# A change to a kernel

A Trainium2 kernel in raw Bass. Each change is traced through the code before it is run; then its result is given, and at the end why.

## The inputs

From the reference program:

~~~python
D_MODEL = 1024
BATCH = 1
SEQ = 512
DEPTH = 1
N_HEADS = 16
HEAD_DIM = 64
N_KV = 4
HPG = N_HEADS // N_KV
ATTN_DIM = N_HEADS * HEAD_DIM
KV_DIM = N_KV * HEAD_DIM
CMP_BLOCK = 32
CMP_STRIDE = 16
CMP_HIDDEN = 256
SEL_BLOCK = 64
N_SEL = 16
WINDOW = 512
Q_BLOCK = 128
FORCE_BONUS = 1e4
LRU_WIDTH = 1024
LRU_BLOCKS = 16
LRU_BW = LRU_WIDTH // LRU_BLOCKS
CONV_W = 4
LRU_C = 8.0
D_FF = -(-8 * D_MODEL // 768) * 256
IN_DIM = ATTN_DIM + 6 * KV_DIM + 3 * N_HEADS + 2 * LRU_WIDTH + 2 * D_MODEL
EPS = 1e-6
DEPTH_2 = 2
CHUNK = 64
QBLK = 128
POOL_WIDTH = D_MODEL
POOL_GROUPS = 4
POOL_GROUP = POOL_WIDTH // POOL_GROUPS
POOL_WINDOWS = (2, 4, 8, 16)
DIFF_QK_DIM = 128
DIFF_V_DIM = 2 * DIFF_QK_DIM
DIFF_HEADS = D_MODEL // DIFF_V_DIM
DIFF_QK_WIDTH = DIFF_HEADS * 2 * DIFF_QK_DIM
DIFF_V_WIDTH = DIFF_HEADS * DIFF_V_DIM
ROT_DIM = DIFF_QK_DIM // 4
ROPE_THETA = 500000.0
N_BRANCHES = 2
IN_WIDTH = POOL_WIDTH + 2 * DIFF_QK_WIDTH + DIFF_V_WIDTH + N_BRANCHES * D_MODEL
def setup_inputs(seed=0):
    out = dict(first_inputs(seed))
    for name, value in second_inputs(seed + 1).items():
        if name != "x":
            out[name + "_2"] = value
    return out
def setup_inputs(seed=0):
    import zlib
    import numpy as np
    out = dict(_drawn_inputs(seed))
    spreads = {}
    factors = {'norm1_g': 4.325,
     'q_norm_g': 8.0,
     'k_norm_g': 8.0,
     'cmp_pos_k': 8.0,
     'cmp_b1_k': 8.0,
     'cmp_b2_k': 21.795,
     'cmp_b1_v': 23.353,
     'cmp_b2_v': 8.0,
     'lru_ba': 8.0,
     'lru_bi': 8.0,
     'norm2_g': 3.099,
     'norm1_g_2': 2.991,
     'q_norm_g_2': 7.037,
     'k_norm_g_2': 6.734,
     'lam_k1_2': 3.096,
     'subln_g_2': 35.154,
     'pool_scale_2': 5.596,
     'norm2_g_2': 3.45}
    for name, (base, spread) in spreads.items():
        noise = np.random.default_rng([zlib.crc32(name.encode()), seed]).standard_normal(out[name].shape)
        drawn = base * np.exp(spread * noise) if base else spread * noise
        out[name] = __import__('jax').numpy.asarray(drawn.astype(out[name].dtype))
    for name, factor in factors.items():
        out[name] = (out[name] * factor).astype(out[name].dtype)
    return out
~~~

## The kernel

This version passes the check below. Parts that the changes do not touch are left out, as marked.

~~~python
from contextlib import ExitStack
import numpy as np
import concourse.bass as bass
from concourse import mybir
F32 = mybir.dt.float32
F32R = mybir.dt.float32r
ALU = mybir.AluOpType
ACT = mybir.ActivationFunctionType
AX = mybir.AxisListType
P = 128
T = 512
TT = T // P
D = 1024
KT = D // P
EPS = 1e-6
HEADS, HD, GROUPS = 16, 64, 4
# ... lines 17 to 21 left out
LAYERS = 2
# ... lines 23 to 25 left out
C_KV, C_CMP, C_Q, C_LRU, C_MIX, C_WO, C_GU, C_DN, C_B2 = np.cumsum(
# ... lines 27 to 30 left out
T_IN, T_KV, T_CMP, T_Q, T_LRU, T_MIX, T_WO, T_GU, T_DN, T_B2 = np.cumsum(
# ... lines 32 to 34 left out
CONST = {}
_at = 0
for _name, _n in (("ident", P), ("ones", P), ("blk", P), ("dist", T), ("cdist", TT * 32),
                  ("cmask", TT * 32), ("slope", HEADS), ("edge", 32), ("lam", 4),
                  ("cos", T), ("sin", T), ("chunk", T)):
# ... lines 40 to 45 stand in the diff
_at = 0
for _name, _n in (("n1", KT), ("n2", KT), ("cw", 4 * KT), ("cb", KT), ("ba", KT), ("bi", KT),
                  ("lam", KT), ("b1k", 2), ("b1v", 2), ("qg", 1), ("kg", 3), ("b2k", 1),
                  ("posk", 16), ("posv", 16)):
    PAR[_name] = slice(_at, _at + _n)
    _at += _n
PAR_N = _at
PAR2 = {}
# ... lines 54 to 56 left out
    PAR2[_name] = slice(_at, _at + _n)
    _at += _n
PAR2_N = _at
# ... lines 60 to 81 left out
    at = CONST["edge"].start
# ... lines 83 to 92 left out
        self.sem, self.names = sem, {x: i for i, x in enumerate(names)}
    def at(self, n, name=None):
        return n * len(self.names) + (len(self.names) if name is None else self.names[name] + 1)
# ... lines 96 to 105 left out
P_DMAS = 37
G_DMAS = 6
def build(nc, a, out):
    with ExitStack() as ctx:
# ... lines 110 to 118 left out
        def sem(name):
            return ctx.enter_context(nc.semaphore(name))
        def steps(name, each):
            return Steps(sem(name), each)
        xT = keep(KT, T)
# ... lines 124 to 126 left out
        con = keep(CONST_2)
        par = keep(PAR_N)
        par2 = keep((LAYERS + 1) * PAR2_N)
        lay = keep(PAR2_N + KT)
        c_rs = keep(T)
        acc_at = top[0]
        acc = keep(T)
        sq = keep(2, T)
# ... lines 135 to 148 left out
        pl = Plan()
        attnT = pl(2, KT, T, dt=F32R)
        after_attn = pl.at
        kn = pl(2, 2, 2, T, dt=F32R)
        vtok = pl(2, 2, TT, GROUPS * HD, dt=F32R)
        kc = pl(2, P, dt=F32R)
        vc = pl(2, 2, P, dt=F32R)
        gates = pl(TT, 3 * HEADS)
# ... lines 157 to 160 left out
        bias = pl(2, T)
# ... lines 162 to 168 left out
        pl = Plan()
        kvraw = pl(12, T)
        gwraw = pl(KT, 48)
        gw = pl(2, KT, 48, dt=F32R)
        w2raw = pl(2, 2, P)
        hidc = pl(2, P)
        kcraw = pl(P)
        assert pl.at <= after_attn
        pl = Plan(before_pair)
# ... lines 178 to 184 stand in the diff
        vcraw2 = pl(GROUPS, HD)
        b2v = pl(HD)
        pl = Plan()
# ... lines 188 to 193 stand in the diff
        bd = pl(2, 2, P, dt=F32R)
        lx = pl(T + 3)
        xc = pl(T)
# ... lines 197 to 202 left out
        pl = Plan()
# ... lines 204 to 215 left out
        pl = Plan(before_qk2)
# ... lines 217 to 222 left out
        pl = Plan(after_a2)
        poolT = pl(KT, T)
        pl = Plan()
        yout = pl(TT, D)
        pl = Plan()
# ... lines 228 to 233 left out
        psA = pb("psA", 2, T)
        psS = pb("psS", 2, T)
        psT = pb("psT", 3, T)
        psO = pb("psO", T)
        ident, ones, blk = con[:, CONST["ident"]], con[:, CONST["ones"]], con[:, CONST["blk"]]
        wload = [sem(f"weights_loaded{s}") for s in range(RAW)]
# ... lines 240 to 249 stand in the diff
        su_dve = steps("setup_vector", ["one"])
        res_act = steps("residual_scalar", ["hi", "square"])
        res_dve = steps("residual_vector", ["lo", "sum"])
        nm_pe = steps("norm_sums", ["sum"])
        nm_act = steps("norm_scalar", ["log", "root", "root2"])
        nm_dve = steps("norm_vector", ["newton", "scale", "zero"])
        hn_act = steps("headnorm_scalar", ["square", "log", "root", "root2", "hi"])
        hn_pe = steps("headnorm_sums", ["sum"])
        hn_dve = steps("headnorm_vector", ["newton", "scale", "apply", "lo"])
        cg_dve = steps("small_split_vector", ["gw_hi", "gw_lo", "w2_hi", "w2_lo", "gates"])
        cg_pe = steps("gate_products", ["gates", "transposed"])
        cg_act = steps("gate_sigmoid", ["all"])
        e_dve0 = steps("blocks_zeroed", ["zero", "hi_k", "lo_k", "hi_v", "lo_v"])
        e_act = steps("blocks_scalar", ["hi", "even", "odd"])
        e_dve = steps("blocks_vector", ["lo", "even", "odd"])
        ch_dve = steps("hidden_bias", ["bias"])
        ch_act = steps("hidden_scalar", ["gelu", "hi"])
        vt_pe = steps("values_transposed", ["all"])
        vt_act = steps("values_hi", ["all"])
        vt_dve = steps("values_lo", ["all"])
        kv_pe = steps("compressed_kv", ["all"])
        kv_dve = steps("compressed_vector", ["k", "v", "v_hi0", "v_hi1", "v_lo0", "v_moved", "v_lo1"])
        pad_dve = steps("padding_zeroed", ["vc", "qz0", "ptc0", "qz1", "ptc1"])
# ... lines 273 to 277 left out
        b_dve = steps("biases", ["head0", "head1", "compressed0", "compressed1"])
# ... lines 279 to 331 left out
        def hi_f(x):
            return x.bitcast(F32)
# ... lines 334 to 341 left out
        w_in, w_in2 = a["w_in"][0], a["w_in_2"]
# ... lines 343 to 347 left out
        def _(sp):
            def load(c, s, parts, dst=None, settle=False):
                if not isinstance(c, int) or c >= RAW:
                    sp.wait_ge(wsplit.sem, wsplit.at(c - RAW))
# ... lines 352 to 354 left out
                for lo, hi, src in parts:
                    sp.dma_start(slot[:, lo:hi, :] if dst is None else dst(slot, lo), src).then_inc(wload[s], 16)
            def stage(c0, n, parts, per=RAW, dst=None):
# ... lines 358 to 364 stand in the diff
            def to_half(slot, b):
# ... lines 366 to 371 stand in the diff
                w1 = a[name][0].rearrange("l d f -> (l d) f")
                for s in range(4):
                    half = w1[(s % 2) * D:(s % 2 + 1) * D, :]
                    load(C_CMP + 4 * kv + s, s, col_tile(half, KT, (s // 2) * P))
# ... lines 376 to 431 left out
        def tail_pe(pe, chunk, free, proj, norm, c0, t0, src, k, n, ff):
# ... lines 433 to 442 left out
            with pe.Fori(0, 4) as i:
                for m in range(2):
                    free(t1 + i * 2 + m)
                    for q in range(3):
                        s = 3 * m + q
# ... lines 448 to 458 stand in the diff
                for kt in kts:
                    i = three(psA[:, n % 2, :], lambda h: wsp[:, n % 2, h, kt, :], lambda h: xg[:, h, kt, :], kt == 0, kt == KT - 1, True)
                if kts[-1] == KT - 1:
                    i.then_inc(used.sem, 1)
            def query_sums(n):
                pe.wait_ge(qs_act.sem, qs_act.at(n))
                mm(psA[:, (n + 1) % 2, :], blk, h_sq[:, :], start=True, stop=True).then_inc(q_pe.sem, 1)
            def scores(U, xs):
                n, hd, br = U // 4, U % 4 // 2, U % 2
                if U % 4 == 0 and 0 in xs:
                    pe.wait_ge(q_dve.sem, q_dve.at(n))
                for x in xs:
                    qt = TT - 1 - x
                    if x >= 2:
                        pe.wait_ge(um_dve.sem, um_dve.at(U, f"max{x - 2}"))
                    elif U % 4 == 2 or U == 1:
                        pe.wait_ge(cm_dve.sem, cm_dve.at(n, "add")) if U > 1 else pe.wait_ge(um_dve.sem, um_dve.at(0, f"max{x + 2}"))
                    elif U:
                        pe.wait_ge(um_dve.sem, um_dve.at(U - 1, f"max{x + 2}"))
                    w = P * (qt + 1)
                    three(psS[:, x % 2, 0:w], lambda h: qz[:, hd, h, qt * P:(qt + 1) * P],
                          lambda h: kn[:, br, n // 4, h, 0:w], True, True).then_inc(us_pe.sem, 1)
# ... lines 481 to 507 left out
            def c_transposes(n):
                pe.wait_ge(cp_dve.sem, cp_dve.at(n))
                if n < 7:
                    pe.wait_ge(q_dve.sem, q_dve.at(n + 1, "newton"))
# ... lines 512 to 515 left out
            def c_values(n, hd):
                pe.wait_ge(cl_dve.sem, cl_dve.at(n))
# ... lines 518 to 527 stand in the diff
                transposes(U)
                scores(U + 2, x4)
                if not last:
# ... lines 531 to 553 left out
        def _(pe):
            mm = nc.tensor.matmul
            def chunk(c, s, dst, rhs, kts=KT, first=True, last=True):
                pe.wait_ge(wsplit.sem, wsplit.at(c))
                w = wsp[:, s % SPLIT]
                for kt in range(kts):
                    for n, (wh, xh) in enumerate(((0, 0), (0, 1), (1, 0))):
                        i = mm(dst, w[:, wh, kt, :], rhs(xh, kt), start=first and kt == 0 and n == 0,
                               stop=last and kt == kts - 1 and n == 2)
                i.then_inc(used.sem, 1)
            def free(t):
                pe.wait_ge(drained.sem, drained.at(t - 2))
# ... lines 566 to 570 left out
            def three(dst, lh, rh, start=False, stop=False, skip=False):
                for n, (x, y) in enumerate(((0, 0), (0, 1), (1, 0))):
                    i = mm(dst, lh(x), rh(y), start=start and n == 0, stop=stop and n == 2, skip_group_check=skip)
                return i
            def norm(k, n):
                pe.wait_ge(res_dve.sem, res_dve.at(n))
                mm(psO[:, :], ones, acc[:, :], start=True, stop=True).then_inc(nm_pe.sem, 1)
            def headnorm(n, sums, w=T):
                pe.wait_ge(hn_act.sem, hn_act.at(n, "square"))
                mm(psO[:, 0:w], sums, h_sq[:, 0:w], start=True, stop=True).then_inc(hn_pe.sem, 1)
            def headnorm2(n, x, after=True):
                if x and after:
                    pe.wait_ge(h2_dve.sem, h2_dve.at(n * 4 + (x - 1), "newton"))
# ... lines 584 to 607 left out
            def products2(n):
                pe.wait_ge(a2_dve.sem, a2_dve.at(n, "lo"))
                for d in range(2):
                    for kt in range(TT):
                        w = T - kt * P
                        i = three(psS[:, d, kt * P:T], lambda h: vtok2[:, h, kt, d * P:(d + 1) * P],
                                  lambda h: PT2[:, h, PT_AT[kt]:PT_AT[kt] + w], kt == 0, kt == TT - 1, True)
                i.then_inc(a2_pe.sem, 1)
            def sums2(n):
                pe.wait_ge(a2_act.sem, a2_act.at(n, "square1"))
# ... lines 618 to 629 stand in the diff
                    i = nc.tensor.transpose(psA[:, f % 2, t * P:(t + 1) * P], xin[:, t, f * P:(f + 1) * P], ident)
                i.then_inc(su_pe.sem, 1)
            norm(0, 7)
            pe.wait_ge(res_dve.sem, res_dve.at(7))
# ... lines 634 to 682 stand in the diff
                for s in range(3):
                    proj(c + s, t + s, s)
                pe.wait_ge(lr_dve.sem, lr_dve.at(m, "w1"))
                for w in range(2):
                    three(psS[:, w, :], lambda h: bd[:, h, w, :], lambda h: xcr[:, h, :], True, True).then_inc(lr_pe.sem, 1)
                proj(c + 3, t + 3, 3, lambda h, kt: attnT[:, h, kt, :])
            with pe.Fori(0, KT // 2) as i:
                for s in range(4):
                    src = lruT if s % 2 else xg
# ... lines 692 to 722 left out
                    pe.wait_ge(h2_dve.sem, h2_dve.at(n * 4 + 6, "newton"))
                    sums2(n)
                    proj(c + 4, t + 4, 4)
                    pe.wait_ge(a2_dve.sem, a2_dve.at(n, "newton"))
# ... lines 727 to 764 left out
        def _(dve):
            v = nc.vector
            count = [0]
            def link(i):
                i.then_inc(su_dve.sem, 1)
                count[0] += 1
                dve.wait_ge(su_dve.sem, count[0])
            def drain(c, t, s, dst):
                dve.wait_ge(used.sem, used.at(c))
                v.scalar_tensor_tensor(dst, psA[:, s % 2, :], -0.5, c_rs[:, :], ALU.mult, ALU.mult).then_inc(drained.sem, 1)
            def flat(b):
                return b[:, :, :, :].rearrange("p h k t -> p h (k t)")
            def residual(n, m, s, gain, add, c=None):
                x = xT[:, :, :].rearrange("p k t -> p (k t)")[:, bass.ds(m * T, T)]
                g2 = flat(xg)
# ... lines 780 to 791 stand in the diff
                dve.wait_ge(nm_act.sem, nm_act.at(k))
                v.scalar_tensor_tensor(n_b[:, :], psO[:, :], D * EPS, n_r2[:, :], ALU.add, ALU.mult).then_inc(nm_dve.sem, 1)
                dve.wait_ge(nm_dve.sem, nm_dve.at(k, "newton"))
                v.scalar_tensor_tensor(c_rs[:, :], n_b[:, :], 3.0, n_r0[:, :], ALU.subtract, ALU.mult).then_inc(nm_dve.sem, 1)
                v.memset(acc[:, :], 0.0).then_inc(nm_dve.sem, 1)
                dve.wait_ge(nm_dve.sem, nm_dve.at(k))
                settled(dve)
            def headnorm(n, src, gain, dst_lo, dst_hi, dim, w=T):
                dve.wait_ge(hn_act.sem, hn_act.at(n, "root2"))
                v.scalar_tensor_tensor(n_b[:, 0:w], psO[:, 0:w], dim * EPS, n_r2[:, 0:w], ALU.add, ALU.mult).then_inc(hn_dve.sem, 1)
                dve.wait_ge(hn_dve.sem, hn_dve.at(n, "newton"))
                v.scalar_tensor_tensor(n_b[:, 0:w], n_b[:, 0:w], 3.0, n_r0[:, 0:w], ALU.subtract, ALU.mult).then_inc(hn_dve.sem, 1)
                dve.wait_ge(hn_dve.sem, hn_dve.at(n, "scale"))
                v.scalar_tensor_tensor(h_t[:, 0:w], src, gain, n_b[:, 0:w], ALU.mult, ALU.mult).then_inc(hn_dve.sem, 1)
                dve.wait_ge(hn_act.sem, hn_act.at(n, "hi"))
# ... lines 807 to 824 stand in the diff
            count[0] += 1
            dve.wait_ge(cg_dve.sem, cg_dve.at(0, "gw_hi"))
            v.tensor_tensor(gw[:, 1], gwraw[:, :, :], hi_f(gw[:, 0]), ALU.subtract).then_inc(cg_dve.sem, 1)
# ... lines 828 to 844 stand in the diff
                dve.wait_ge(e_dve.sem, e_dve.at(n, "lo"))
# ... lines 846 to 883 stand in the diff
                dve.wait_ge(qr_act.sem, qr_act.at(n))
                v.scalar_tensor_tensor(n_b[:, :], psA[:, (n + 1) % 2, :], HD * EPS, n_r2[:, :], ALU.add, ALU.mult).then_inc(q_dve.sem, 1)
                dve.wait_ge(q_dve.sem, q_dve.at(n, "newton"))
                v.scalar_tensor_tensor(n_b[:, :], n_b[:, :], 3.0, n_r0[:, :], ALU.subtract, ALU.mult).then_inc(q_dve.sem, 1)
                dve.wait_ge(q_dve.sem, q_dve.at(n, "scale"))
                v.scalar_tensor_tensor(h_t[:, :], qraw[:, :], pcol("qg"), n_b[:, :], ALU.mult, ALU.mult).then_inc(q_dve.sem, 1)
            def query_lo(n):
                for hd in range(2):
                    rows = slice(hd * HD, (hd + 1) * HD)
                    dve.wait_ge(qi_act.sem, qi_act.at(n, f"head{hd}"))
                    v.tensor_tensor(qz[rows, hd, 1, :], h_t[rows, :], hi_f(qz[rows, hd, 0, :]), ALU.subtract).then_inc(q_dve.sem, 1)
            def biases(n, hds, c=False):
                for hd in hds:
                    h = CONST["slope"].start + n + 8 * hd
                    dst, name = (cbias, "cdist") if c else (bias, "dist")
                    v.tensor_scalar(dst[:, hd, :], con[:, CONST[name]], con[:, h:h + 1], None, ALU.mult).then_inc(b_dve.sem, 1)
# ... lines 900 to 936 left out
                dve.wait_ge(cm_dve.sem, cm_dve.at(n, "add"))
# ... lines 938 to 957 left out
            def out_lo(n, hd):
                rows = slice(hd * HD, (hd + 1) * HD)
# ... lines 960 to 969 left out
                if U + 1 < 32:
                    probabilities(U + 1)
# ... lines 972 to 983 stand in the diff
            for n in range(8):
                U, last = 4 * n, n == 7
# ... lines 986 to 1041 left out
                step(v.tensor_scalar(xc[:, :], lx[:, 3:T + 3], col("cw", m + 3 * KT), col("cb", m), ALU.mult, ALU.add))
                for k in range(3):
                    own(f"tap{k}")
                    step(v.scalar_tensor_tensor(xc[:, :], lx[:, 2 - k:T + 2 - k], col("cw", m + (2 - k) * KT), xc[:, :],
                                                ALU.mult, ALU.add))
# ... lines 1047 to 1121 left out
                step(v.scalar_tensor_tensor(n_b[:, :], psO[:, :], QK2 * EPS, n_r2[:, :], ALU.add, ALU.mult), "newton")
                step(v.scalar_tensor_tensor(n_b[:, :], n_b[:, :], 3.0, n_r0[:, :], ALU.subtract, ALU.mult), "scale")
                step(v.scalar_tensor_tensor(norm2[:, :], raw2[:, x, :], layer_col("kg" if x >= 2 else "qg"), n_b[:, :], ALU.mult, ALU.mult), "apply")
# ... lines 1125 to 1147 left out
                        step(v.tensor_tensor_reduce(out=Pm2[:, c, P_AT[qt]:P_AT[qt] + w], in0=con2[:, CON2["chunk"]][:, T - w:T],
                                                    in1=psS[:, x % 2, 0:w], scale=1.0, scalar=-3.3e38, op0=ALU.add, op1=ALU.max,
                                                    accum_out=st2[:, o + qt:o + qt + 1]))
# ... lines 1151 to 1176 left out
                dve.wait_ge(a2_dve.sem, a2_dve.at(n, "newton"))
# ... lines 1178 to 1181 left out
                    v.scalar_tensor_tensor(af[:, bass.ds(h * 2 * T + d * T, T)] if not isinstance(h, int) else aT2[:, 2 * h + d, :], os2[:, d, :], layer_col("sub", d), n_b[:, :],
                                           ALU.mult, ALU.mult).then_inc(a2_dve.sem, 1)
            dve.wait_ge(c2_in, 16)
            with dve.Fori(0, LAYERS) as l:
# ... lines 1186 to 1190 left out
                once(v.tensor_scalar(lay[:, PAR2["qg"].start:PAR2["kg"].stop], lay[:, PAR2["qg"].start:PAR2["kg"].stop], -0.5, None, ALU.mult), "gains")
                init = con[:, bass.ds(l * 2 + CONST["lam"].start, 1)]
                once(v.tensor_scalar(lay[:, PAR2["sub"]], lay[:, PAR2["sub"]], con[:, bass.ds(l * 2 + (CONST["lam"].start + 1), 1)], None, ALU.mult), "sub")
# ... lines 1194 to 1272 left out
                    v.tensor_scalar(poolT[:, m, :], psA[:, m % 2, :], layer_col("ps", m), None, ALU.mult).then_inc(drained.sem, 1)
# ... lines 1274 to 1288 left out
                def gain(name):
                    start = PAR2_N if name == "next" else PAR2[name].start
                    return lambda m: lay[:, bass.ds(m + start, 1)]
                tail_dve(c0 + L_WO, t0 + U_WO, l * 2 + 3, l * 16 + 24, l * FT + FT, gain("n2"), gain("next"))
        @block.scalar
        def _(act):
# ... lines 1295 to 1336 stand in the diff
                ac(n_r2[:, 0:w], sums, ACT.Ln, bias=small[:, 60:61], scale=1.0 / dim).then_inc(of.sem, 1)
                act.wait_ge(of.sem, of.at(n, "log"))
# ... lines 1339 to 1346 left out
            def norm(k):
                logexp()
                act.wait_ge(nm_pe.sem, nm_pe.at(k))
                roots(psO[:, :], D, nm_act, k)
            def headnorm(n, src, dst_hi, dim, w=T):
                ac(h_sq[:, 0:w], src, ACT.Square).then_inc(hn_act.sem, 1)
                act.wait_ge(hn_pe.sem, hn_pe.at(n))
                roots(psO[:, 0:w], dim, hn_act, n, w)
                act.wait_ge(hn_dve.sem, hn_dve.at(n, "apply"))
                ac(dst_hi, h_t[:, 0:w], ACT.Copy).then_inc(hn_act.sem, 1)
            def pcol(name, i=0):
                return par[:, PAR[name].start + i:PAR[name].start + i + 1]
# ... lines 1359 to 1362 left out
            for n in range(4):
                kv, x = n // 2, n % 2
                if n:
                    act.wait_ge(e_dve.sem, e_dve.at(n - 1))
                    act.wait_ge(e_act.sem, e_act.at(n - 1))
                act.wait_ge(drained.sem, drained.at(T_KV + n))
                ac(Et[:, 0], kvraw[:, n, :], ACT.Copy).then_inc(e_act.sem, 1)
# ... lines 1370 to 1393 stand in the diff
            def query_roots(n):
                act.wait_ge(q_pe.sem, q_pe.at(n))
                roots(psA[:, (n + 1) % 2, :], HD, qr_act, n)
            def query_hi(n):
                act.wait_ge(q_dve.sem, q_dve.at(n, "apply"))
                for hd in range(2):
                    rows = slice(hd * HD, (hd + 1) * HD)
# ... lines 1401 to 1417 left out
            def c_hi(n):
                act.wait_ge(ct_pe.sem, ct_pe.at(n))
                ac(PTc[0][0:HD, :], psA[0:HD, n % 2, :], ACT.Copy).then_inc(ch_act2.sem, 1)
            def out_hi(n, hd):
                rows = slice(hd * HD, (hd + 1) * HD)
                act.wait_ge(cv_pe.sem, cv_pe.at(2 * n + hd))
                ac(attnT[rows, 0, n, :], psO[rows, :], ACT.Copy).then_inc(oh_act.sem, 1)
# ... lines 1425 to 1430 stand in the diff
            for n in range(8):
                U, last = 4 * n, n == 7
# ... lines 1433 to 1625 left out
~~~

## The check

Each version is built for the chip and then run in the instruction-level simulator with its race detector on. The run must end, and the outputs must be finite and agree with the reference within bounds. A version can fail by a data race, a semaphore race, a deadlock, NaN or inf, wrong values, a read of memory that it has not written, or a refusal by the build. The simulator fills memory that was never written with NaN and refuses most reads of bytes that still belong to an earlier tile.

## Change 1, to the kernel above

~~~diff
--- before.py
+++ after.py
@@ -40,6 +40,7 @@
     CONST[_name] = slice(_at, _at + _n)
     _at += _n
 CONST_N = _at
+CONST_1 = CONST["dist"].start
 CONST_2 = CONST["cos"].start
 CON2 = {n: slice(x.start - CONST_2, x.stop - CONST_2) for n, x in CONST.items() if x.start >= CONST_2}
 PAR = {}
@@ -178,7 +179,7 @@
         E = pl(2, 2, 5, 264, dt=F32R)
         Et = pl(2, T, dt=F32R)
         w2 = pl(2, 2, 2, P, dt=F32R)
-        gsc = sq[:, 1, :]
+        gsc = pl(T)
         hidr = pl(2, 2, 2, P, dt=F32R)
         bcol = pl(8)
         vcraw = pl(GROUPS, HD)
@@ -188,6 +189,7 @@
         xin = pl(TT, D)
         prow = pl(P)
         prow2 = pl(P)
+        prow0 = pl(P)
         pl = Plan(after_attn)
         lruT = pl(2, KT, T, dt=F32R)
         lruw = pl(2, KT, HD)
@@ -240,10 +242,11 @@
         wsplit = steps("weights_split", ["hi", "lo"])
         used = steps("chunk_used", ["all"])
         drained = steps("tile_drained", ["all"])
-        x_in = sem("x_loaded")
+        x_in = [sem(f"x_loaded{h}") for h in range(2)]
         c_in = sem("constants_loaded")
         c2_in = sem("constants2_loaded")
         p_in = sem("parameters_loaded")
+        g1_in = sem("first_gain_loaded")
         g_in = sem("small_weights_loaded")
         lw_in = sem("lru_weights_loaded")
         su_pe = steps("setup_transposed", ["one"])
@@ -358,7 +361,8 @@
                 with sp.Fori(0, n // per) as i:
                     for s in range(per):
                         load(c0 + i * per + s, s % RAW, parts(i, s), dst)
-            sp.dma_start(xin[:, :, :], a["x"][0].rearrange("(t p) d -> p t d", p=P)).then_inc(x_in, 16)
+            for h, cols in enumerate((slice(0, D // 2), slice(D // 2, D))):
+                sp.dma_start(xin[:, :, cols], a["x"][0, :, cols].rearrange("(t p) d -> p t d", p=P)).then_inc(x_in[h], 16)
             wc = w_in.rearrange("(k p) n -> p k n", p=P)
             def halves(col, apart):
                 return [(b, 0, wc[:, :, bass.ds(col + b * apart, HD)]) for b in range(2)]
@@ -366,6 +370,42 @@
                 return slot[:, :, b * HD:(b + 1) * HD]
             for s in range(RAW):
                 load(s, s, halves(D + s // 2 * GROUPS * HD + s % 2 * HD, 2 * HD), to_half)
+            sp.dma_start(con[:, CONST_1:], a["const"][:, CONST_1:CONST_2]).then_inc(p_in, 16)
+            done = [0]
+            def rows(dst, r0, src, cols=slice(0, P)):
+                n = src.shape[0]
+                sp.dma_start(dst[r0:r0 + n, cols], src).then_inc(p_in, 16)
+                done[0] += 1
+            def vec(name, l=0):
+                return a[name][l].rearrange("(r p) -> r p", p=P)
+            for key, name in (("n1", "norm1_g"), ("n2", "norm2_g"), ("cb", "conv_b"), ("ba", "lru_ba"), ("bi", "lru_bi"),
+                              ("lam", "lru_lambda"), ("b1k", "cmp_b1_k"), ("b1v", "cmp_b1_v")):
+                rows(prow, PAR[key].start, vec(name))
+            rows(prow, PAR["cw"].start, a["conv_w"][0].rearrange("k o (m p) -> (k o m) p", p=P))
+            for half in range(2):
+                cols = slice(half * HD, (half + 1) * HD)
+                rows(prow, PAR["qg"].start, a["q_norm_g"], cols)
+                rows(prow, PAR["kg"].start, a["k_norm_g"][0], cols)
+                rows(prow, PAR["b2k"].start, a["cmp_b2_k"], cols)
+            for key, name in (("posk", "cmp_pos_k"), ("posv", "cmp_pos_v")):
+                rows(prow, PAR[key].start, a[name][0].rearrange("(j l) d -> j (l d)", l=2))
+            for l in range(LAYERS):
+                for key, name in (("n1", "norm1_g_2"), ("n2", "norm2_g_2"), ("ps", "pool_scale_2"), ("qg", "q_norm_g_2"),
+                                  ("kg", "k_norm_g_2"), ("sub", "subln_g_2")):
+                    rows(prow2, l * PAR2_N + PAR2[key].start, vec(name, l))
+                for j, name in enumerate(("lam_q1_2", "lam_k1_2", "lam_q2_2", "lam_k2_2")):
+                    rows(prow2, l * PAR2_N + PAR2["lam"].start + j, vec(name, l))
+            assert done[0] == P_DMAS, done
+            gd = 0
+            for dst, src in ((gwraw[:, :, :], w_in.rearrange("(k p) n -> p k n", p=P)[:, :, 2560:2608]),
+                             (w2raw[:, 0, :, 0:HD], a["cmp_w2_k"][0].rearrange("(k p) d -> p k d", p=P)),
+                             (w2raw[:, 0, :, HD:P], a["cmp_w2_k"][0].rearrange("(k p) d -> p k d", p=P)),
+                             (w2raw[:, 1, :, 0:HD], a["cmp_w2_v"][0].rearrange("(k p) d -> p k d", p=P)),
+                             (w2raw[:, 1, :, HD:P], a["cmp_w2_v"][0].rearrange("(k p) d -> p k d", p=P)),
+                             (b2v[0:32, :], a["cmp_b2_v"][0].partition_broadcast(32))):
+                sp.dma_start(dst, src).then_inc(g_in, 16)
+                gd += 1
+            assert gd == G_DMAS
             stage(C_KV + 4, 8, lambda i, s: halves(i * (2 * GROUPS * HD) + D + (2 + s // 2) * GROUPS * HD + s % 2 * HD, 2 * HD),
                   dst=to_half)
             for kv, name in enumerate(("cmp_w1_k", "cmp_w1_v")):
@@ -448,11 +488,14 @@
                         chunk(c1 + i * 6 + s, s, psA[:, m, :], lambda h, kt: hid[:, h, q * KT + kt, :],
                               min(KT, FT - q * KT), q == 0, q == 2)
             norm(k + 1, n + 15)
-        def attention_pe(pe, chunk, free, three):
+        def attention_pe(pe, free, three, compressed, compressed_norm):
             mm = nc.tensor.matmul
             def query(n, kts):
                 if kts[0] == 0:
-                    free(T_Q + n)
+                    if n < 2:
+                        pe.wait_ge(drained.sem, drained.at(T_CMP + n))
+                    else:
+                        free(T_Q + n)
                     if n:
                         pe.wait_ge(q_dve.sem, q_dve.at(n - 1, "newton"))
                     pe.wait_ge(wsplit.sem, wsplit.at(C_Q + n))
@@ -518,10 +561,16 @@
                 three(psO[:, :], lambda h: vc[:, h, n // 4, :], lambda h: PTc[h][:, :], False, True, True).then_inc(cv_pe.sem, 1)
             x4 = range(4)
             query(0, range(KT))
+            pe.wait_ge(drained.sem, drained.at(T_CMP + 1))
             query_sums(0)
+            compressed()
             query(1, range(KT))
-            scores(0, x4)
+            pe.wait_ge(kv_dve.sem, kv_dve.at(0, "v"))
+            scores(0, (0, 1))
+            compressed_norm()
+            scores(0, (2, 3))
             scores(1, x4)
+            pe.wait_ge(hn_dve.sem, hn_dve.at(4))
             c_scores(0)
             for n in range(8):
                 U, last = 4 * n, n == 7
@@ -618,12 +667,11 @@
                 mm(psO[:, :], ones, Pm2[:, 1, 0:T], start=True, stop=False)
                 mm(psO[:, :], ones, Pm2[:, 1, T:2 * T], start=False, stop=True).then_inc(a2_pe.sem, 1)
             pe.wait_ge(c_in, 16)
-            pe.wait_ge(p_in, P_DMAS * 16)
-            nc.tensor.transpose(psT[:, 0, 0:PAR_N], prow[0:PAR_N, :], con[0:PAR_N, 0:PAR_N]).then_inc(su_pe.sem, 1)
-            nc.tensor.transpose(psT[:, 1, 0:2 * PAR2_N], prow2[0:2 * PAR2_N, :],
-                                con[0:2 * PAR2_N, 0:2 * PAR2_N]).then_inc(su_pe.sem, 1)
-            pe.wait_ge(x_in, 16)
+            pe.wait_ge(g1_in, 16)
+            nc.tensor.transpose(psT[:, 0, 0:KT], prow0[0:KT, :], con[0:KT, 0:KT]).then_inc(su_pe.sem, 1)
             for f in range(KT):
+                if f % 4 == 0:
+                    pe.wait_ge(x_in[f // 4], 16)
                 if f >= 2:
                     free(f)
                 for t in range(TT):
@@ -634,49 +682,61 @@
             with pe.Fori(0, 3) as i:
                 for s in range(4):
                     proj(C_KV + i * 4 + s, T_KV + i * 4 + s, s)
+            pe.wait_ge(p_in, P_DMAS * 16 + 16)
+            nc.tensor.transpose(psS[:, 1, 0:PAR_N], prow[0:PAR_N, :], con[0:PAR_N, 0:PAR_N]).then_inc(su_pe.sem, 1)
+            nc.tensor.transpose(psS[:, 1, 256:256 + 2 * PAR2_N], prow2[0:2 * PAR2_N, :],
+                                con[0:2 * PAR2_N, 0:2 * PAR2_N]).then_inc(su_pe.sem, 1)
             pe.wait_ge(cg_dve.sem, cg_dve.at(0, "gw_lo"))
             for kt in range(KT):
                 i = three(psS[0:48, 0, :], lambda h: gw[:, h, kt, :], lambda h: xg[:, h, kt, :], kt == 0, kt == KT - 1)
             i.then_inc(cg_pe.sem, 1)
-            pe.wait_ge(cg_dve.sem, cg_dve.at(0, "gates"))
-            for t in range(TT):
-                i = nc.tensor.transpose(psS[:, 1, 48 * t:48 * t + 48], gsc[0:48, t * P:(t + 1) * P], con[0:48, 0:48])
-            i.then_inc(cg_pe.sem, 1)
-            pe.wait_ge(e_act.sem, e_act.at(3))
-            pe.wait_ge(e_dve.sem, e_dve.at(3))
-            for kv in range(2):
-                for s in range(4):
-                    m, half = s // 2, s % 2
-                    if half == 0:
-                        free(T_CMP + 2 * kv + m)
-                    chunk(C_CMP + 4 * kv + s, s, psA[:, m, 0:160].rearrange("p (g n) -> p g n", n=32),
-                          lambda h, kt: E[:, kv, h, :, half * KT + kt:half * KT + kt + 249:8],
-                          first=half == 0, last=half == 1)
-            for n in range(4):
-                if n:
-                    pe.wait_ge(hn_dve.sem, hn_dve.at(n - 1, "newton"))
-                else:
-                    pe.wait_ge(nm_dve.sem, nm_dve.at(0, "newton"))
-                headnorm(n, blk)
-            for n in range(4):
-                if n == 3:
-                    pe.wait_ge(vt_dve.sem, vt_dve.at(0))
+            def v_transposes(n):
                 src = kvraw[:, (6, 7, 10, 11)[n], :]
                 for t in range(TT):
                     i = nc.tensor.transpose(psT[:, n % 3, t * P:(t + 1) * P], src[:, t * P:(t + 1) * P], ident)
                 i.then_inc(vt_pe.sem, 1)
-            pe.wait_ge(drained.sem, drained.at(T_CMP + 3))
-            for kt in range(2):
-                i = three(psS[:, 0, 0:P], lambda h: w2[:, 0, h, kt, :], lambda h: hidr[:, 0, h, kt, :], kt == 0, kt == 1)
-            for g in range(GROUPS):
+            pe.wait_ge(drained.sem, drained.at(T_KV + 11))
+            for n in range(3):
+                v_transposes(n)
+            def gate_transposes():
+                for t in range(TT):
+                    i = nc.tensor.transpose(psT[:, 1, 48 * t:48 * t + 48], gsc[0:48, t * P:(t + 1) * P], con[0:48, 0:48])
+                i.then_inc(cg_pe.sem, 1)
+            pe.wait_ge(nm_dve.sem, nm_dve.at(0, "newton"))
+            headnorm(0, blk)
+            pe.wait_ge(e_act.sem, e_act.at(3))
+            pe.wait_ge(e_dve.sem, e_dve.at(3))
+            pe.wait_ge(cg_dve.sem, cg_dve.at(0, "gates"))
+            for kv, bank in enumerate((psA, psS)):
+                for s in range(4):
+                    m, half = s // 2, s % 2
+                    if half == 0 and kv == 0:
+                        free(T_CMP + m)
+                    chunk(C_CMP + 4 * kv + s, s, bank[:, m, 0:160].rearrange("p (g n) -> p g n", n=32),
+                          lambda h, kt: E[:, kv, h, :, half * KT + kt:half * KT + kt + 249:8],
+                          first=half == 0, last=half == 1)
+                    n = 2 * kv + (s + 1) // 2
+                    if half == 1 and n < 4:
+                        pe.wait_ge(hn_dve.sem, hn_dve.at(n - 1, "newton"))
+                        headnorm(n, blk)
+                    if half == 1 and n == 1:
+                        pe.wait_ge(vt_dve.sem, vt_dve.at(1))
+                        v_transposes(3)
+                        gate_transposes()
+            def compressed():
+                pe.wait_ge(drained.sem, drained.at(T_CMP + 3))
                 for kt in range(2):
-                    i = three(psS[0:32, 1, 256 + g * HD:256 + (g + 1) * HD],
-                              lambda h: hidr[:, 1, h, kt, 32 * g:32 * g + 32],
-                              lambda h: w2[:, 1, h, kt, 0:HD], kt == 0, kt == 1)
-            i.then_inc(kv_pe.sem, 1)
-            pe.wait_ge(hn_dve.sem, hn_dve.at(3, "newton"))
-            headnorm(4, blk, P)
-            attention_pe(pe, chunk, free, three)
+                    i = three(psS[:, 0, 0:P], lambda h: w2[:, 0, h, kt, :], lambda h: hidr[:, 0, h, kt, :], kt == 0, kt == 1)
+                for g in range(GROUPS):
+                    for kt in range(2):
+                        i = three(psS[0:32, 1, 256 + g * HD:256 + (g + 1) * HD],
+                                  lambda h: hidr[:, 1, h, kt, 32 * g:32 * g + 32],
+                                  lambda h: w2[:, 1, h, kt, 0:HD], kt == 0, kt == 1)
+                i.then_inc(kv_pe.sem, 1)
+            def compressed_norm():
+                pe.wait_ge(hn_dve.sem, hn_dve.at(3, "newton"))
+                headnorm(4, blk, P)
+            attention_pe(pe, free, three, compressed, compressed_norm)
             pe.wait_ge(lw_dve.sem, lw_dve.at(0))
             with pe.Fori(0, KT) as m:
                 c, t = C_LRU + m * 4, T_LRU + m * 4
@@ -780,12 +840,11 @@
                 if add:
                     dve.wait_ge(used.sem, used.at(c))
                     v.tensor_tensor(x, x, psA[:, s, :], ALU.add).then_inc(drained.sem, 1)
-                else:
-                    dve.wait_ge(su_pe.sem, 3 + n)
-                    v.tensor_copy(x, psA[:, s, :]).then_inc(drained.sem, 1)
                 dve.wait_ge(res_act.sem, res_act.at(n, "hi"))
                 v.scalar_tensor_tensor(g2[:, 1, bass.ds(m * T, T)], x, gain, hi_f(g2[:, 0, bass.ds(m * T, T)]),
                                        ALU.mult, ALU.subtract).then_inc(res_dve.sem, 1)
+                if not add and n:
+                    dve.wait_ge(res_dve.sem, res_dve.at(n - 1))
                 dve.wait_ge(res_act.sem, res_act.at(n, "square"))
                 v.tensor_tensor(acc[:, :], acc[:, :], sq[:, s, :], ALU.add).then_inc(res_dve.sem, 1)
             def norm(k):
@@ -807,18 +866,23 @@
                 v.tensor_tensor(dst_lo, h_t[:, 0:w], hi_f(dst_hi), ALU.subtract).then_inc(hn_dve.sem, 1)
             def pcol(name, i=0):
                 return par[:, PAR[name].start + i:PAR[name].start + i + 1]
+            def setup_copy(f):
+                dve.wait_ge(su_pe.sem, 2 + f)
+                v.tensor_copy(xT[:, f, :], psA[:, f % 2, :]).then_inc(drained.sem, 1)
             v.memset(small[:, 60:61], EPS).then_inc(eps_in.sem, 1)
             link(v.memset(acc[:, :], 0.0))
             link(v.memset(par2[:, :], 0.0))
-            link(v.memset(E[:, :, :, :, :].bitcast(F32), 0.0))
+            link(v.memset(E[:, :, :, 0:GROUPS, T // 2:].bitcast(F32), 0.0))
+            link(v.memset(E[:, :, :, GROUPS, :].bitcast(F32), 0.0))
             v.memset(vc[:, :, :, :].bitcast(F32), 0.0).then_inc(pad_dve.sem, 1)
-            dve.wait_ge(su_pe.sem, 2)
-            link(v.tensor_copy(par[:, :], psT[:, 0, 0:PAR_N]))
-            link(v.tensor_copy(par2[:, 0:2 * PAR2_N], psT[:, 1, 0:2 * PAR2_N]))
+            dve.wait_ge(su_pe.sem, 1)
+            link(v.tensor_copy(par[:, PAR["n1"]], psT[:, 0, 0:KT]))
+            setup_copy(0)
             for f in range(KT):
+                if f + 1 < KT:
+                    setup_copy(f + 1)
                 residual(f, f, f % 2, pcol("n1", f), False)
-            for name in ("qg", "kg"):
-                link(v.tensor_scalar(par[:, PAR[name]], par[:, PAR[name]], -0.5, None, ALU.mult))
+            norm(0)
             dve.wait_ge(g_in, G_DMAS * 16)
             v.tensor_copy(gw[:, 0], gwraw[:, :, :]).then_inc(cg_dve.sem, 1)
             v.tensor_copy(w2[:, :, 0], w2raw[:, :, :, :]).then_inc(su_dve.sem, 1)
@@ -828,17 +892,7 @@
             for kv in range(2):
                 dve.wait_ge(su_dve.sem, count[0])
                 v.tensor_tensor(w2[:, kv, 1], w2raw[:, kv], hi_f(w2[:, kv, 0]), ALU.subtract).then_inc(cg_dve.sem, 1)
-            norm(0)
-            for kv, name in enumerate(("posk", "posv")):
-                link(v.tensor_copy(E[:, kv, 0, 4, 0:16], par[:, PAR[name]]))
-                link(v.tensor_tensor(E[:, kv, 1, 4, 0:16], par[:, PAR[name]], hi_f(E[:, kv, 0, 4, 0:16]), ALU.subtract))
-            kvf = kvraw[:, :, :].rearrange("p k t -> p (k t)")
-            with dve.Fori(0, 3) as i:
-                for s in range(4):
-                    drain(C_KV + i * 4 + s, T_KV + i * 4 + s, s, kvf[:, bass.ds(i * 4 * T + s * T, T)])
-            dve.wait_ge(cg_pe.sem, cg_pe.at(0, "gates"))
-            v.scalar_tensor_tensor(gsc[0:48, :], psS[0:48, 0, :], -0.5, c_rs[0:48, :], ALU.mult, ALU.mult).then_inc(cg_dve.sem, 1)
-            for n in range(4):
+            def blocks(n):
                 kv, x = n // 2, n % 2
                 dve.wait_ge(e_act.sem, e_act.at(n, "hi"))
                 v.tensor_tensor(Et[:, 1], kvraw[:, n, :], hi_f(Et[:, 0]), ALU.subtract).then_inc(e_dve.sem, 1)
@@ -846,38 +900,42 @@
                 for odd in range(2):
                     v.tensor_copy(E[odd * HD:(odd + 1) * HD, kv, :, 2 * x + 1, 0:T // 2],
                                   Et[HD:P, :, odd::2]).then_inc(e_dve.sem, 1)
-            for n in range(4):
-                kv, m = n // 2, n % 2
-                dve.wait_ge(used.sem, used.at(C_CMP + 2 * n + 1))
-                v.tensor_tensor(bcol[:, n:n + 1], psA[:, m, P:P + 1], pcol("b1v" if kv else "b1k", m), ALU.add).then_inc(ch_dve.sem, 1)
-                dve.wait_ge(ch_act.sem, ch_act.at(n))
-                v.tensor_tensor(hidr[:, kv, 1, m], hidc[:, m, :], hi_f(hidr[:, kv, 0, m]), ALU.subtract).then_inc(drained.sem, 1)
-            for n in range(4):
+            for n in range(12):
+                drain(C_KV + n, T_KV + n, n, kvraw[:, n, :])
+                if 4 <= n < 8:
+                    blocks(n - 4)
+            dve.wait_ge(su_pe.sem, KT + 3)
+            link(v.tensor_copy(par[:, KT:], psS[:, 1, KT:PAR_N]))
+            link(v.tensor_copy(par2[:, 0:2 * PAR2_N], psS[:, 1, 256:256 + 2 * PAR2_N]))
+            for name in ("qg", "kg"):
+                link(v.tensor_scalar(par[:, PAR[name]], par[:, PAR[name]], -0.5, None, ALU.mult))
+            for kv, name in enumerate(("posk", "posv")):
+                link(v.tensor_copy(E[:, kv, 0, GROUPS, 0:16], par[:, PAR[name]]))
+                link(v.tensor_tensor(E[:, kv, 1, GROUPS, 0:16], par[:, PAR[name]], hi_f(E[:, kv, 0, GROUPS, 0:16]), ALU.subtract))
+            dve.wait_ge(cg_pe.sem, cg_pe.at(0, "gates"))
+            v.scalar_tensor_tensor(gsc[0:48, :], psS[0:48, 0, :], -0.5, c_rs[0:48, :], ALU.mult, ALU.mult).then_inc(cg_dve.sem, 1)
+            def key_norm(n):
                 br, x = n // 2, n % 2
                 headnorm(n, kvraw[:, 4 + 4 * br + x, :], pcol("kg", 1 + br), kn[:, br, x, 1], kn[:, br, x, 0], HD)
-            for n in range(4):
+            def value_lo(n):
                 br, x = n // 2, n % 2
                 dve.wait_ge(vt_act.sem, vt_act.at(n))
                 v.tensor_tensor(vtok[:, br, 1, :, x * P:(x + 1) * P], psT[:, n % 3, :].rearrange("p (k d) -> p k d", d=P),
                                 hi_f(vtok[:, br, 0, :, x * P:(x + 1) * P]), ALU.subtract).then_inc(vt_dve.sem, 1)
-            dve.wait_ge(kv_pe.sem, 1)
-            v.tensor_scalar(kcraw[:, :], psS[:, 0, 0:P], pcol("b2k"), None, ALU.add).then_inc(kv_dve.sem, 1)
-            v.tensor_tensor(vcraw[0:32], psS[0:32, 1, 256:512].rearrange("p (g d) -> p g d", d=HD),
-                            b2v[0:32, :].unsqueeze(1).broadcast_to([32, GROUPS, HD]), ALU.add).then_inc(kv_dve.sem, 1)
-            dve.wait_ge(kv_dve.sem, kv_dve.at(0, "v"))
-            dve.wait_ge(pad_dve.sem, pad_dve.at(0, "vc"))
-            def diagonal(h, b):
-                return vc[32 * b:32 * b + 32, h, :, b * HD:(b + 1) * HD]
-            for b in range(2):
-                v.tensor_copy(diagonal(0, b), vcraw[0:32, b::2, :]).then_inc(kv_dve.sem, 1)
-            for b in range(2):
-                dve.wait_ge(kv_dve.sem, kv_dve.at(0, f"v_hi{b}"))
-                if b:
-                    v.tensor_copy(vcraw2[32:64], vcraw[0:32]).then_inc(kv_dve.sem, 1)
-                    dve.wait_ge(kv_dve.sem, kv_dve.at(0, "v_moved"))
-                src = (vcraw, vcraw2)[b][32 * b:32 * b + 32, b::2, :]
-                v.tensor_tensor(diagonal(1, b), src, hi_f(diagonal(0, b)), ALU.subtract).then_inc(kv_dve.sem, 1)
-            headnorm(4, kcraw[:, :], pcol("kg", 0), kc[:, 1], kc[:, 0], HD, P)
+            key_norm(0)
+            for n in range(3):
+                value_lo(n)
+            for n in range(1, 4):
+                key_norm(n)
+                if n == 1:
+                    value_lo(3)
+            for n in range(4):
+                kv, m = n // 2, n % 2
+                dve.wait_ge(used.sem, used.at(C_CMP + 2 * n + 1))
+                bank = (psA, psS)[kv]
+                v.tensor_tensor(bcol[:, n:n + 1], bank[:, m, P:P + 1], pcol("b1v" if kv else "b1k", m), ALU.add).then_inc(ch_dve.sem, 1)
+                dve.wait_ge(ch_act.sem, ch_act.at(n))
+                v.tensor_tensor(hidr[:, kv, 1, m], hidc[:, m, :], hi_f(hidr[:, kv, 0, m]), ALU.subtract).then_inc(drained.sem, 1)
             def query(n):
                 drain(C_Q + n, T_Q + n, n, qraw[:, :])
             def query_norm(n):
@@ -972,12 +1030,30 @@
             for hd in range(2):
                 v.memset(qz[HD - hd * HD:P - hd * HD, hd, :, :].bitcast(F32), 0.0).then_inc(pad_dve.sem, 1)
                 v.memset(PTc[hd][HD:P, :].bitcast(F32), 0.0).then_inc(pad_dve.sem, 1)
+            biases(0, (0, 1))
+            biases(0, (0, 1), True)
             query(0)
             query_norm(0)
             query_lo(0)
-            biases(0, (0, 1))
-            biases(0, (0, 1), True)
+            dve.wait_ge(kv_pe.sem, 1)
+            v.tensor_scalar(kcraw[:, :], psS[:, 0, 0:P], pcol("b2k"), None, ALU.add).then_inc(kv_dve.sem, 1)
+            v.tensor_tensor(vcraw[0:32], psS[0:32, 1, 256:512].rearrange("p (g d) -> p g d", d=HD),
+                            b2v[0:32, :].unsqueeze(1).broadcast_to([32, GROUPS, HD]), ALU.add).then_inc(kv_dve.sem, 1)
+            dve.wait_ge(kv_dve.sem, kv_dve.at(0, "v"))
+            dve.wait_ge(pad_dve.sem, pad_dve.at(0, "vc"))
+            def diagonal(h, b):
+                return vc[32 * b:32 * b + 32, h, :, b * HD:(b + 1) * HD]
+            for b in range(2):
+                v.tensor_copy(diagonal(0, b), vcraw[0:32, b::2, :]).then_inc(kv_dve.sem, 1)
+            for b in range(2):
+                dve.wait_ge(kv_dve.sem, kv_dve.at(0, f"v_hi{b}"))
+                if b:
+                    v.tensor_copy(vcraw2[32:64], vcraw[0:32]).then_inc(kv_dve.sem, 1)
+                    dve.wait_ge(kv_dve.sem, kv_dve.at(0, "v_moved"))
+                src = (vcraw, vcraw2)[b][32 * b:32 * b + 32, b::2, :]
+                v.tensor_tensor(diagonal(1, b), src, hi_f(diagonal(0, b)), ALU.subtract).then_inc(kv_dve.sem, 1)
             query(1)
+            headnorm(4, kcraw[:, :], pcol("kg", 0), kc[:, 1], kc[:, 0], HD, P)
             maxima(0, range(4))
             maxima(1, range(4))
             probabilities(0)
@@ -1295,42 +1371,8 @@
             ac = nc.scalar.activation
             def flat(b):
                 return b[:, :, :, :].rearrange("p h k t -> p h (k t)")
-            act.dma_start(con[:, :], a["const"][:, 0:CONST_2]).then_inc(c_in, 16)
-            done = [0]
-            def rows(dst, r0, src, cols=slice(0, P)):
-                n = src.shape[0]
-                act.dma_start(dst[r0:r0 + n, cols], src).then_inc(p_in, 16)
-                done[0] += 1
-            def vec(name, l=0):
-                return a[name][l].rearrange("(r p) -> r p", p=P)
-            for key, name in (("n1", "norm1_g"), ("n2", "norm2_g"), ("cb", "conv_b"), ("ba", "lru_ba"), ("bi", "lru_bi"),
-                              ("lam", "lru_lambda"), ("b1k", "cmp_b1_k"), ("b1v", "cmp_b1_v")):
-                rows(prow, PAR[key].start, vec(name))
-            rows(prow, PAR["cw"].start, a["conv_w"][0].rearrange("k o (m p) -> (k o m) p", p=P))
-            for half in range(2):
-                cols = slice(half * HD, (half + 1) * HD)
-                rows(prow, PAR["qg"].start, a["q_norm_g"], cols)
-                rows(prow, PAR["kg"].start, a["k_norm_g"][0], cols)
-                rows(prow, PAR["b2k"].start, a["cmp_b2_k"], cols)
-            for key, name in (("posk", "cmp_pos_k"), ("posv", "cmp_pos_v")):
-                rows(prow, PAR[key].start, a[name][0].rearrange("(j l) d -> j (l d)", l=2))
-            for l in range(LAYERS):
-                for key, name in (("n1", "norm1_g_2"), ("n2", "norm2_g_2"), ("ps", "pool_scale_2"), ("qg", "q_norm_g_2"),
-                                  ("kg", "k_norm_g_2"), ("sub", "subln_g_2")):
-                    rows(prow2, l * PAR2_N + PAR2[key].start, vec(name, l))
-                for j, name in enumerate(("lam_q1_2", "lam_k1_2", "lam_q2_2", "lam_k2_2")):
-                    rows(prow2, l * PAR2_N + PAR2["lam"].start + j, vec(name, l))
-            assert done[0] == P_DMAS, done
-            gd = 0
-            for dst, src in ((gwraw[:, :, :], w_in.rearrange("(k p) n -> p k n", p=P)[:, :, 2560:2608]),
-                             (w2raw[:, 0, :, 0:HD], a["cmp_w2_k"][0].rearrange("(k p) d -> p k d", p=P)),
-                             (w2raw[:, 0, :, HD:P], a["cmp_w2_k"][0].rearrange("(k p) d -> p k d", p=P)),
-                             (w2raw[:, 1, :, 0:HD], a["cmp_w2_v"][0].rearrange("(k p) d -> p k d", p=P)),
-                             (w2raw[:, 1, :, HD:P], a["cmp_w2_v"][0].rearrange("(k p) d -> p k d", p=P)),
-                             (b2v[0:32, :], a["cmp_b2_v"][0].partition_broadcast(32))):
-                act.dma_start(dst, src).then_inc(g_in, 16)
-                gd += 1
-            assert gd == G_DMAS
+            act.dma_start(con[:, 0:CONST_1], a["const"][:, 0:CONST_1]).then_inc(c_in, 16)
+            act.dma_start(prow0[0:KT, :], a["norm1_g"][0].rearrange("(r p) -> r p", p=P)).then_inc(g1_in, 16)
             def logexp():
                 nc.scalar.preload_act_table_set("natural_log_exp_and_others")
             def roots(sums, dim, of, n, w=T):
@@ -1370,24 +1412,32 @@
                 act.wait_ge(e_dve.sem, e_dve.at(n, "lo"))
                 for odd in range(2):
                     ac(E[odd * HD:(odd + 1) * HD, kv, :, 2 * x, 0:T // 2], hi_f(Et[0:HD, :, odd::2]), ACT.Copy).then_inc(e_act.sem, 1)
+            logexp()
+            def key_norm(n):
+                br, x = n // 2, n % 2
+                headnorm(n, kvraw[:, 4 + 4 * br + x, :], kn[:, br, x, 0], HD)
+            def value_hi(n):
+                br, x = n // 2, n % 2
+                act.wait_ge(vt_pe.sem, vt_pe.at(n))
+                ac(vtok[:, br, 0, :, x * P:(x + 1) * P], psT[:, n % 3, :].rearrange("p (k d) -> p k d", d=P), ACT.Copy).then_inc(vt_act.sem, 1)
+            act.wait_ge(drained.sem, drained.at(T_KV + 9))
+            key_norm(0)
+            for n in range(3):
+                value_hi(n)
+            for n in range(1, 4):
+                key_norm(n)
+                if n == 1:
+                    value_hi(3)
             act.wait_ge(cg_pe.sem, cg_pe.at(0))
-            ac(gates[:, :, :], psS[:, 1, 0:192].rearrange("p (t g) -> p t g", g=48), ACT.Sigmoid).then_inc(cg_act.sem, 1)
+            ac(gates[:, :, :], psT[:, 1, 0:192].rearrange("p (t g) -> p t g", g=48), ACT.Sigmoid).then_inc(cg_act.sem, 1)
             for n in range(4):
                 kv, m = n // 2, n % 2
                 act.wait_ge(ch_dve.sem, n + 1)
-                ac(hidc[:, m, :], psA[:, m, 0:P], ACT.Gelu_apprx_tanh, bias=bcol[:, n:n + 1]).then_inc(ch_act.sem, 1)
+                bank = (psA, psS)[kv]
+                ac(hidc[:, m, :], bank[:, m, 0:P], ACT.Gelu_apprx_tanh, bias=bcol[:, n:n + 1]).then_inc(ch_act.sem, 1)
                 act.wait_ge(ch_act.sem, ch_act.at(n, "gelu"))
                 ac(hidr[:, kv, 0, m], hidc[:, m, :], ACT.Copy).then_inc(ch_act.sem, 1)
             logexp()
-            for n in range(4):
-                br, x = n // 2, n % 2
-                headnorm(n, kvraw[:, 4 + 4 * br + x, :], kn[:, br, x, 0], HD)
-            for n in range(4):
-                br, x = n // 2, n % 2
-                act.wait_ge(vt_pe.sem, vt_pe.at(n))
-                ac(vtok[:, br, 0, :, x * P:(x + 1) * P], psT[:, n % 3, :].rearrange("p (k d) -> p k d", d=P), ACT.Copy).then_inc(vt_act.sem, 1)
-            act.wait_ge(kv_dve.sem, kv_dve.at(0, "k"))
-            headnorm(4, kcraw[:, :], kc[:, 0], HD, P)
             def query_square(n):
                 act.wait_ge(drained.sem, drained.at(T_Q + n))
                 ac(h_sq[:, :], qraw[:, :], ACT.Square).then_inc(qs_act.sem, 1)
@@ -1425,6 +1475,8 @@
             query_square(0)
             query_roots(0)
             query_hi(0)
+            act.wait_ge(kv_dve.sem, kv_dve.at(0, "k"))
+            headnorm(4, kcraw[:, :], kc[:, 0], HD, P)
             query_square(1)
             exps(0)
             exps(1)
~~~

### Trace

1. The hunks in order.
- `CONST_1` splits `con` at column 384 (`dist`).
- `gsc` becomes its own `pl(T)`.
- `prow0 = pl(P)` follows `prow2` in the plan that holds `xin`.
- `x_in` becomes two semaphores, and `g1_in` is new.
- SP loads `xin` in two column halves, then issues the rest of `con`, the 37 parameter rows and the 6 small loads, formerly on ACT.
- `attention_pe` takes `compressed` and `compressed_norm`; the first scores interleave with them.
- PE transposes `prow0` first (psT bank 0), `xin` next, and `prow`/`prow2` only after the twelve KV projections (psS bank 1). Gate transposes move to psT bank 1, and the value half of the compressed chunks to psS.
- DVE: `setup_copy` is taken out of `residual`, an `acc` wait is added, the `E` memset shrinks, the KV drains are unrolled with `blocks` between them, and key norms, value copies and compressed work are reordered.
- ACT: its setup DMAs leave except two; its order follows DVE's.

2. Counts of `su_pe`. `prow0` gives 1, the eight `xin` groups give 2 to 9, the two late transposes give 10 and 11. `setup_copy(f)` waits `2 + f`: 2 for f=0, 5 for f=3, 9 for f=7. The parameter copy waits `KT + 3` = 11. All match.

3. Counts of `p_in`. Rows: 8 + 1 + 6 + 2 + 2·(6+4) = 37, and the `con` tail adds one. PE waits `P_DMAS * 16 + 16`, the full total, so no partial count can satisfy it. `x_in[0]`, `x_in[1]` and `g1_in` carry one DMA each and are waited at 16. Column groups f=0..3 read columns 0 to 511, which is half 0. This closes.

4. Setup pipeline. Could `setup_copy(f+1)` collide with PE in psA? PE's `free(f)` for f≥2 waits `drained.at(f-2)`, so f=2 enters bank 0 only after copy 0; f=7 waits for copy 5. The added `res_dve.at(n - 1)` orders successive `acc` adds. The gain columns come from `link(v.tensor_copy(par[:, PAR["n1"]], ...))`, which DVE waits on before the first copy. ACT's residual waits are left out.

5. The `E` memset. Does any element stay unwritten? Groups 0..3 are zeroed from column 256 on and group 4 throughout; `blocks` and ACT write groups `2*x` and `2*x+1`, columns `0:T // 2`, for x=0,1, both `kv`, both halves of the partitions. Coverage is complete before PE's `e_act.at(3)` and `e_dve.at(3)`. The position columns are written before the `gates` step that PE also waits for.

6. psS bank 1. The late transposes write columns up to 121 and from 256; DVE copies both under `link`, then `gsc` signals `gates`. PE waits `cg_dve.at(0, "gates")` before the kv=1 chunks use psS. `compressed()` waits `drained.at(T_CMP + 3)`, after the last bias and gelu reads. Closed for those accesses.

7. psT. The gate transposes go to bank 1 after `vt_dve.at(1)`, so tile 1 has been read by both ACT and DVE; `v_transposes(3)` uses bank 0 after tile 0 was read. This also closes.

8. The lifetime of `prow` is now longer: from its load at the start to a transpose after all KV projections. Which bytes does it occupy? The plan is `pl = Plan()`, then `xin = pl(TT, D)`, `prow = pl(P)`, `prow2 = pl(P)`, `prow0 = pl(P)`. In 4-byte words from the default start: `xin` 0..4095, `prow` 4096..4223, `prow2` 4224..4351, `prow0` 4352..4479.

9. What else starts at the default? `pl = Plan()` followed by `kvraw = pl(12, T)`, words 0..6143. `gwraw`, `gw`, `w2raw`, `hidc`, `kcraw` add 384 + 768 + 512 + 256 + 128, giving 8192, exactly the `attnT` size 2·8·512 that `assert pl.at <= after_attn` compares against. Both calls use the same default start, although the `Plan` class itself is left out. Thus `kvraw[:, 8, :]` is words 4096..4607 and covers all of `prow`, `prow2` and `prow0`. `xin` covers tiles 0..7, but its transposes finish before the KV drains begin, so only the rows are in question.

10. Is the write to tile 8 ordered after the row loads and after their transpose? DVE runs `drain(C_KV + n, T_KV + n, n, kvraw[:, n, :])` for n=0..11. At n=8 it waits `used.at(C_KV + 8)` and writes words 4096..4607. `used` comes from PE's projection 8, which waits for split weights and a free bank. PE's first wait on `p_in` stands after the loop `for s in range(4): proj(C_KV + i * 4 + s, ...)`, past projection 11. DVE itself never waits `p_in`. SP issued the rows earlier than the chunk 8 load, but the Trainium skill's page on DMA states that DMAs on one queue are not completion-ordered and that the completion semaphore is the ordering available. DVE's `g_in` wait covers the six small loads, not the rows. So no printed line orders the row DMA's writes to `prow` before DVE's write to the same bytes.

11. The transposing side. PE's `free(T_KV + 10)` requires `drained.at(T_KV + 8)` before projection 10, while `prow` is read after projection 11. The drain of tile 8 is therefore always complete before `nc.tensor.transpose(psS[:, 1, 0:PAR_N], prow[0:PAR_N, :], ...)`. If the rows landed first, as is likely, the transpose reads projected keys or values in place of parameters, and `par[:, KT:]` is wrong on every such schedule. In the old code the transposes preceded the projections, so the aliasing was harmless. `prow0` is transposed before any drain and is safe.

12. The other direction: rows landing late would overwrite drained tile 8, a tile that the window key norm reads. Both come from the same unordered pair of writes.

13. Remaining places, briefly. `query` n=0,1 wait `drained.at(T_CMP + n)`, matching psA's reuse. `headnorm(4)` on ACT follows `query_hi(0)`, and PE reaches `compressed_norm` after a wait for the `kv_dve` step `v` and scores that need only `q_dve`, both available by then; no cycle appears. `gsc` grows its plan by 2 KiB; the total cannot be formed from the printed lines.

14. Weighing. The overwritten parameters would give finite wrong values, but before a comparison is made the race detector meets DMA writes to `prow` and DVE's write to `kvraw[:, 8, :]` with no semaphore between them. That unordered pair exists on every schedule. The forecast is a data race, with wrong values as the next possibility.

Verdict before the run: it fails with a data race (chance of passing: 4 in 100).

### Result

The version produced NaN or inf.

~~~text
NonfiniteError: dt.float32@psO_set:[[512, 128], [1, 2]]_acted has 128 nonfinite elements, 50%
~~~

## Trying a fix

Steps 9 and 11 found it: tile 8 of `kvraw` overwrites `prow2`, whose late transpose feeds the lambda columns. The message's two `psO` columns by 128 partitions likely hold their exponentials; 128 nonfinite elements, 50%, is one column. The rows need bytes unused until both transposes finish.

~~~diff
--- before.py
+++ after.py
@@ -188,4 +188,5 @@
         pl = Plan()
         xin = pl(TT, D)
+        pl = Plan(after_attn)
         prow = pl(P)
         prow2 = pl(P)
~~~

The three row tiles now share words with the start of `kn`. Its first writes follow `headnorm(0)` on PE, queued after both late transposes, and ACT waits `hn_pe`, so `prow` and `prow2` survive. No space is added and no count changes. What remains is a left-out early use of those bytes, or a second fault in the reordered attention that the bad parameters hid; both seem unlikely. Chance of passing: 83 in 100.

The patched version passed the check.

The pass bears out the overlap: with the rows on `kn`'s first words, no drain writes them before their transposes. The patch cures the fault, adds no wait and keeps the late transposes; it was not run on a chip. It gives up no overlap. `prow0` moved too, though it did not need to. That the two columns were the lambda exponentials stays a guess at left-out lines.

## Why change 1 failed

The rule comes from the code: a semaphore chain that ends a write before a read protects nothing when that write replaces the bytes to be read. Before the change, both transposes stood ahead of the projections, so the reuse came after the last read. Semaphores order the overwrite before the late read, so a chip would likewise read wrong parameters once the rows land before the drain (not run).

The trace in hindsight. The cause was reached in steps 8 to 11; step 14 ranked it wrongly. It put "a data race" first, saying the pair "exists on every schedule", and left "wrong values as the next possibility".

Two things were not weighed. First, step 11 had already shown by semaphores that the drain precedes the transpose. That corruption needs no race to be reported wherever the rows land early, which step 11 itself called likely.

Second, step 11 stopped at "`par[:, KT:]` is wrong" and did not follow `prow2`. The printed `rows(prow2, l * PAR2_N + PAR2["lam"].start + j, vec(name, l))` puts lambda vectors there. Arbitrary projections in their place can make large dot products, so "would give finite wrong values" in step 14 was an unchecked assumption, and the failing run shows it false.

Step 10 is also wrong to set `g_in` aside, and the unordered pair of steps 12 and 14 falls with it. SP issues the `gwraw` load after the rows, and its 128 partitions spread it over all 16 DMA engines. The Trainium skill's page on DMA says that each engine's completion increment lands only after every earlier write from that engine. DVE waits for the full `g_in` count before its first drain, so the rows have landed by then: the drain of tile 8 always replaces them, and they cannot land late on top of it. The run stopped on the nonfinite value and reported no race.

To carry over. When a read moves later past work that reuses the same plan's bytes, lay out both plans in words and see which write the existing semaphores now force before the read. Then follow the corrupted values to their consumers before calling them finite.
